# Explicit ring slots for the last static weight chunks (second-layer modulation and attention output weights) and the matching load order

A Trainium2 kernel in raw Bass, reviewed for correctness before it was run.

## The reference

~~~python
import math
import jax, jax.numpy as jnp
from jax import lax
import numpy as np
D_MODEL = 1024
BATCH = 1
SEQ = 128
DEPTH = 2
DEC_BATCH = 1
DEC_SEQ = 256
PAST_LEN = 128
GRID_W = 64
N_EVEN = (DEPTH + 1) // 2
N_ODD = DEPTH // 2
N_MOD = 6
EPS = 1e-6
SSD_HEADDIM = 64
SSD_HEADS = D_MODEL // SSD_HEADDIM
D_SSD = SSD_HEADS * SSD_HEADDIM
SSD_GROUPS = 4
SSD_STATE = 128
SSD_CHUNK = 128
CONV_W = 5
CONV_CH = D_SSD + 2 * SSD_GROUPS * SSD_STATE
D_SGU = D_MODEL
SGU_GROUPS = 4
SGU_GDIM = D_SGU // SGU_GROUPS
SGU_CHUNK = 128
IN_COLS = D_SSD + CONV_CH + 2 * SSD_HEADS + 2 * D_SGU
MLA_HEADS = 8
Q_RANK = 384
KV_RANK = 256
QK_NOPE = 128
QK_ROPE = 64
V_HEAD = 128
QK_DIM = QK_NOPE + QK_ROPE
ROPE_AXIS = QK_ROPE // 2
ROPE_THETA = 10000.0
Q_BLOCK = 128
D_FF = 2816
N_EXPERTS = 8
TOP_K = 2
MOE_BLOCK = 128
kernel_name = 'hybrid_ssd_sgu_mla_dit_step'
def rms_norm(x):
    xf = x.astype(jnp.float32)
    return (xf * lax.rsqrt(jnp.mean(xf * xf, axis=-1, keepdims=True) + EPS)).astype(x.dtype)
def modulate(x, shift, scale):
    return rms_norm(x) * (1 + scale) + shift
def decay_matrix(cs):
    t = cs.shape[-1]
    lower = jnp.tril(jnp.ones((t, t), dtype=bool))
    return jnp.exp(jnp.where(lower, cs[..., :, None] - cs[..., None, :], -jnp.inf))
def ssd_scan(x, dt, a, bm, cm, init_state):
    f32 = jnp.float32
    b, l, h, p = x.shape
    nc = l // SSD_CHUNK
    hpg = h // SSD_GROUPS
    xc = (x.astype(f32) * dt[..., None]).reshape(b, nc, SSD_CHUNK, h, p)
    ac = jnp.moveaxis((dt * a).reshape(b, nc, SSD_CHUNK, h), 3, 1)
    a_cs = jnp.cumsum(ac, axis=-1)
    bc = bm.astype(f32).reshape(b, nc, SSD_CHUNK, SSD_GROUPS, SSD_STATE)
    cc = cm.astype(f32).reshape(b, nc, SSD_CHUNK, SSD_GROUPS, SSD_STATE)
    cb = jnp.repeat(jnp.einsum('bclgn,bcsgn->bcgls', cc, bc), hpg, axis=2)
    y_diag = jnp.einsum('bchls,bhcls,bcshp->bclhp', cb, decay_matrix(a_cs), xc)
    b_h = jnp.repeat(bc, hpg, axis=3)
    c_h = jnp.repeat(cc, hpg, axis=3)
    decay_to_end = jnp.exp(a_cs[..., -1:] - a_cs)
    chunk_states = jnp.einsum('bclhn,bhcl,bclhp->bchpn', b_h, decay_to_end, xc)
    chunk_states = jnp.concatenate([init_state.astype(f32)[:, None], chunk_states], axis=1)
    chunk_cs = jnp.cumsum(jnp.pad(a_cs[..., -1], ((0, 0), (0, 0), (1, 0))), axis=-1)
    states = jnp.einsum('bhzc,bchpn->bzhpn', decay_matrix(chunk_cs), chunk_states)
    y_off = jnp.einsum('bclhn,bchpn,bhcl->bclhp', c_h, states[:, :-1], jnp.exp(a_cs))
    y = (y_diag + y_off).reshape(b, l, h, p).astype(x.dtype)
    return y, states[:, -1].astype(init_state.dtype)
def centred_dwconv(x, w, bias):
    k = w.shape[0]
    pad = k // 2
    l = x.shape[1]
    xp = jnp.pad(x, ((0, 0), (pad, pad), (0, 0)))
    return sum(xp[:, i:i + l] * w[i] for i in range(k)) + bias
def spatial_gating(u, v, sgu_norm, w_sp, b_sp):
    b, l, _ = v.shape
    nc = l // SGU_CHUNK
    vb = (rms_norm(v) * sgu_norm).reshape(b, nc, SGU_CHUNK, SGU_GROUPS, SGU_GDIM)
    sv = jnp.einsum('gts,bcsgd->bctgd', w_sp, vb) + b_sp.T[:, :, None]
    return u * sv.reshape(b, l, D_SGU)
def ssd_sgu_mixer(h, init_state, w_in, conv_w, conv_b, dt_bias, a_log, d_skip, ssd_norm,
                  sgu_norm, w_sp, b_sp, w_out):
    b, l, _ = h.shape
    i1 = D_SSD
    i2 = i1 + CONV_CH
    i3 = i2 + 2 * SSD_HEADS
    i4 = i3 + D_SGU
    z, xbc, dt_raw, u, v = jnp.split(h @ w_in, [i1, i2, i3, i4], axis=-1)
    xbc = jax.nn.silu(centred_dwconv(xbc, conv_w, conv_b))
    xs, bm, cm = jnp.split(xbc, [D_SSD, D_SSD + SSD_GROUPS * SSD_STATE], axis=-1)
    xs = xs.reshape(b, l, SSD_HEADS, SSD_HEADDIM)
    bm = bm.reshape(b, l, SSD_GROUPS, SSD_STATE)
    cm = cm.reshape(b, l, SSD_GROUPS, SSD_STATE)
    dt = jax.nn.softplus(dt_raw.astype(jnp.float32).reshape(b, l, 2, SSD_HEADS) + dt_bias.astype(jnp.float32))
    a = -jnp.exp(a_log.astype(jnp.float32))
    y_f, s_f = ssd_scan(xs, dt[:, :, 0], a[0], bm, cm, init_state[:, 0])
    y_b, s_b = ssd_scan(xs[:, ::-1], dt[:, ::-1, 1], a[1], bm[:, ::-1], cm[:, ::-1], init_state[:, 1])
    y = y_f + y_b[:, ::-1] + xs * d_skip[:, None]
    y = rms_norm(y.reshape(b, l, D_SSD) * jax.nn.silu(z)) * ssd_norm
    y_sgu = spatial_gating(u, v, sgu_norm, w_sp, b_sp)
    out = jnp.concatenate([y, y_sgu], axis=-1) @ w_out
    return out, jnp.stack([s_f, s_b], axis=1)
def rope_rotate(x, ang):
    m = ang.shape[-1]
    cos = jnp.cos(ang)[:, None, :].astype(x.dtype)
    sin = jnp.sin(ang)[:, None, :].astype(x.dtype)
    x1, x2 = x[..., :m], x[..., m:]
    return jnp.concatenate([x1 * cos - x2 * sin, x1 * sin + x2 * cos], axis=-1)
def axial_rope(x):
    l = x.shape[1]
    rows = l // GRID_W
    row = jnp.repeat(jnp.arange(rows), GRID_W).astype(jnp.float32)
    col = jnp.tile(jnp.arange(GRID_W), rows).astype(jnp.float32)
    inv = ROPE_THETA ** (-jnp.arange(0, ROPE_AXIS, 2, dtype=jnp.float32) / ROPE_AXIS)
    xr = x[..., QK_NOPE:QK_NOPE + ROPE_AXIS]
    xc = x[..., QK_NOPE + ROPE_AXIS:]
    return jnp.concatenate([x[..., :QK_NOPE], rope_rotate(xr, row[:, None] * inv),
                            rope_rotate(xc, col[:, None] * inv)], axis=-1)
def mla_queries(h, w_dq, q_a_norm, w_uq, q_norm):
    b, l, _ = h.shape
    q = (rms_norm(h @ w_dq) * q_a_norm) @ w_uq
    return rms_norm(q.reshape(b, l, MLA_HEADS, QK_DIM)) * q_norm
def mla_compress_kv(h, w_dkv, kv_a_norm):
    kv_a = h @ w_dkv
    return rms_norm(kv_a[..., :KV_RANK]) * kv_a_norm, kv_a[..., KV_RANK:]
def mla_expand_kv(c_kv, k_pe, w_ukv, k_norm):
    b, l, _ = c_kv.shape
    kv = (c_kv @ w_ukv).reshape(b, l, MLA_HEADS, QK_NOPE + V_HEAD)
    k = jnp.concatenate([kv[..., :QK_NOPE],
                         jnp.broadcast_to(k_pe[:, :, None, :], (b, l, MLA_HEADS, QK_ROPE))], axis=-1)
    return rms_norm(k) * k_norm, kv[..., QK_NOPE:]
def attention(q, k, v):
    b, lq, h, dh = q.shape
    nb = lq // Q_BLOCK
    qb = jnp.moveaxis(q.reshape(b, nb, Q_BLOCK, h, dh), 1, 0)
    scale = dh ** -0.5
    def one_block(qi):
        s = jnp.einsum('bqhd,bkhd->bhqk', qi, k, preferred_element_type=jnp.float32) * scale
        p = jax.nn.softmax(s, axis=-1).astype(v.dtype)
        return jnp.einsum('bhqk,bkhd->bqhd', p, v)
    o = lax.map(one_block, qb)
    return jnp.moveaxis(o, 0, 1).reshape(b, lq, h, v.shape[-1])
def mla_output(o, w_o):
    b, l = o.shape[:2]
    return o.reshape(b, l, MLA_HEADS * V_HEAD) @ w_o
def swiglu(h, wg, wu, wd):
    return (jax.nn.silu(h @ wg) * (h @ wu)) @ wd
def moe_swiglu(h, w_router, wg, wu, wd):
    shp = h.shape
    t = h.reshape(-1, shp[-1])
    n_tok = t.shape[0]
    logits = jnp.einsum('td,de->te', t, w_router, preferred_element_type=jnp.float32)
    top_logit, top_e = lax.top_k(logits, TOP_K)
    gates = jax.nn.softmax(top_logit, axis=-1)
    n_assign = n_tok * TOP_K
    flat_e = top_e.reshape(-1)
    order = jnp.argsort(flat_e)
    e_sorted = flat_e[order]
    tok_sorted = order // TOP_K
    gate_sorted = gates.reshape(-1)[order]
    counts = jnp.bincount(flat_e, length=N_EXPERTS)
    padded = (counts + MOE_BLOCK - 1) // MOE_BLOCK * MOE_BLOCK
    pad_end = jnp.cumsum(padded)
    pad_start = pad_end - padded
    start = jnp.cumsum(counts) - counts
    dest = pad_start[e_sorted] + (jnp.arange(n_assign) - start[e_sorted])
    n_rows = -(-n_assign // MOE_BLOCK) * MOE_BLOCK + N_EXPERTS * MOE_BLOCK
    n_blocks = n_rows // MOE_BLOCK
    buf = jnp.zeros((n_rows, shp[-1]), t.dtype).at[dest].set(t[tok_sorted])
    block_e = jnp.minimum(jnp.searchsorted(pad_end, jnp.arange(n_blocks) * MOE_BLOCK, side='right'),
                          N_EXPERTS - 1)
    def expert_block(args):
        xb, e = args
        return (jax.nn.silu(xb @ wg[e]) * (xb @ wu[e])) @ wd[e]
    out = lax.map(expert_block, (buf.reshape(n_blocks, MOE_BLOCK, shp[-1]), block_e)).reshape(n_rows, shp[-1])
    y = jnp.zeros_like(t).at[tok_sorted].add(out[dest] * gate_sorted[:, None].astype(t.dtype))
    return y.reshape(shp)
def setup_inputs(seed: int = 0) -> dict:
    key = jax.random.key(seed)
    ks = iter(jax.random.split(key, 48))
    f32 = jnp.float32
    def nrm(shape, scale):
        return jax.random.normal(next(ks), shape, f32) * scale
    def gain(shape):
        return 1.0 + nrm(shape, 0.02)
    dt0 = jnp.exp(jax.random.uniform(next(ks), (N_EVEN, 2, SSD_HEADS), f32,
                                     minval=math.log(1e-3), maxval=math.log(1e-1)))
    dt_bias = dt0 + jnp.log(-jnp.expm1(-dt0))
    a_log = jnp.log(jax.random.uniform(next(ks), (N_EVEN, 2, SSD_HEADS), f32, minval=1.0, maxval=16.0))
    return {
        'x_prompt': nrm((BATCH, SEQ, D_MODEL), 1.0),
        'x_sample': nrm((DEC_BATCH, DEC_SEQ, D_MODEL), 1.0),
        'c': nrm((DEC_BATCH, D_MODEL), 1.0),
        'state_ssm': nrm((DEC_BATCH, N_EVEN, 2, SSD_HEADS, SSD_HEADDIM, SSD_STATE), 0.5),
        'cache_ckv': nrm((DEC_BATCH, N_ODD, PAST_LEN, KV_RANK), 1.0),
        'cache_kpe': nrm((DEC_BATCH, N_ODD, PAST_LEN, QK_ROPE), 1.0),
        'c_ctx': nrm((D_MODEL,), 1.0),
        'w_mod': nrm((DEPTH, D_MODEL, N_MOD * D_MODEL), 0.5 * D_MODEL ** -0.5),
        'b_mod': nrm((DEPTH, N_MOD * D_MODEL), 0.02),
        'w_in': nrm((N_EVEN, D_MODEL, IN_COLS), D_MODEL ** -0.5),
        'conv_w': nrm((N_EVEN, CONV_W, CONV_CH), CONV_W ** -0.5),
        'conv_b': nrm((N_EVEN, CONV_CH), 0.02),
        'dt_bias': dt_bias,
        'a_log': a_log,
        'd_skip': gain((N_EVEN, SSD_HEADS)),
        'ssd_norm': gain((N_EVEN, D_SSD)),
        'sgu_norm': gain((N_EVEN, D_SGU)),
        'w_sp': nrm((N_EVEN, SGU_GROUPS, SGU_CHUNK, SGU_CHUNK), SGU_CHUNK ** -0.5),
        'b_sp': gain((N_EVEN, SGU_GROUPS, SGU_CHUNK)),
        'w_out': nrm((N_EVEN, D_SSD + D_SGU, D_MODEL), (D_SSD + D_SGU) ** -0.5),
        'ffn_w_gate': nrm((N_EVEN, D_MODEL, D_FF), D_MODEL ** -0.5),
        'ffn_w_up': nrm((N_EVEN, D_MODEL, D_FF), D_MODEL ** -0.5),
        'ffn_w_down': nrm((N_EVEN, D_FF, D_MODEL), D_FF ** -0.5),
        'w_dq': nrm((N_ODD, D_MODEL, Q_RANK), D_MODEL ** -0.5),
        'q_a_norm': gain((N_ODD, Q_RANK)),
        'w_uq': nrm((N_ODD, Q_RANK, MLA_HEADS * QK_DIM), Q_RANK ** -0.5),
        'w_dkv': nrm((N_ODD, D_MODEL, KV_RANK + QK_ROPE), D_MODEL ** -0.5),
        'kv_a_norm': gain((N_ODD, KV_RANK)),
        'w_ukv': nrm((N_ODD, KV_RANK, MLA_HEADS * (QK_NOPE + V_HEAD)), KV_RANK ** -0.5),
        'q_norm': gain((N_ODD, QK_DIM)),
        'k_norm': gain((N_ODD, QK_DIM)),
        'w_o': nrm((N_ODD, MLA_HEADS * V_HEAD, D_MODEL), (MLA_HEADS * V_HEAD) ** -0.5),
        'router': nrm((N_ODD, D_MODEL, N_EXPERTS), D_MODEL ** -0.5),
        'moe_w_gate': nrm((N_ODD, N_EXPERTS, D_MODEL, D_FF), D_MODEL ** -0.5),
        'moe_w_up': nrm((N_ODD, N_EXPERTS, D_MODEL, D_FF), D_MODEL ** -0.5),
        'moe_w_down': nrm((N_ODD, N_EXPERTS, D_FF, D_MODEL), D_FF ** -0.5),
    }
def reference(x_prompt, x_sample, c, state_ssm, cache_ckv, cache_kpe, c_ctx, w_mod, b_mod,
              w_in, conv_w, conv_b, dt_bias, a_log, d_skip, ssd_norm, sgu_norm, w_sp, b_sp, w_out,
              ffn_w_gate, ffn_w_up, ffn_w_down,
              w_dq, q_a_norm, w_uq, w_dkv, kv_a_norm, w_ukv, q_norm, k_norm, w_o,
              router, moe_w_gate, moe_w_up, moe_w_down):
    xp, xs = x_prompt, x_sample
    silu_ctx = jax.nn.silu(c_ctx)
    silu_c = jax.nn.silu(c)
    new_ssm, new_ckv, new_kpe = [], [], []
    for i in range(DEPTH):
        j = i // 2
        mp = jnp.split(silu_ctx @ w_mod[i] + b_mod[i], N_MOD, axis=-1)
        ms = jnp.split((silu_c @ w_mod[i] + b_mod[i])[:, None, :], N_MOD, axis=-1)
        hp = modulate(xp, mp[0], mp[1])
        hs = modulate(xs, ms[0], ms[1])
        if i % 2 == 0:
            mix = (w_in[j], conv_w[j], conv_b[j], dt_bias[j], a_log[j], d_skip[j], ssd_norm[j],
                   sgu_norm[j], w_sp[j], b_sp[j], w_out[j])
            zero_state = jnp.zeros((xp.shape[0], 2, SSD_HEADS, SSD_HEADDIM, SSD_STATE), xp.dtype)
            op, ctx_state = ssd_sgu_mixer(hp, zero_state, *mix)
            os_, _ = ssd_sgu_mixer(hs, state_ssm[:, j], *mix)
            new_ssm.append(ctx_state)
        else:
            qp = mla_queries(hp, w_dq[j], q_a_norm[j], w_uq[j], q_norm[j])
            ckv_p, kpe_p = mla_compress_kv(hp, w_dkv[j], kv_a_norm[j])
            kp, vp = mla_expand_kv(ckv_p, kpe_p, w_ukv[j], k_norm[j])
            op = mla_output(attention(qp, kp, vp), w_o[j])
            new_ckv.append(ckv_p)
            new_kpe.append(kpe_p)
            qs = axial_rope(mla_queries(hs, w_dq[j], q_a_norm[j], w_uq[j], q_norm[j]))
            ckv_s, kpe_s = mla_compress_kv(hs, w_dkv[j], kv_a_norm[j])
            ks_, vs_ = mla_expand_kv(ckv_s, kpe_s, w_ukv[j], k_norm[j])
            kc, vc = mla_expand_kv(cache_ckv[:, j], cache_kpe[:, j], w_ukv[j], k_norm[j])
            os_ = mla_output(attention(qs, jnp.concatenate([kc, axial_rope(ks_)], axis=1),
                                       jnp.concatenate([vc, vs_], axis=1)), w_o[j])
        xp = xp + mp[2] * op
        xs = xs + ms[2] * os_
        hp = modulate(xp, mp[3], mp[4])
        hs = modulate(xs, ms[3], ms[4])
        if i % 2 == 0:
            fp = swiglu(hp, ffn_w_gate[j], ffn_w_up[j], ffn_w_down[j])
            fs = swiglu(hs, ffn_w_gate[j], ffn_w_up[j], ffn_w_down[j])
        else:
            fp = moe_swiglu(hp, router[j], moe_w_gate[j], moe_w_up[j], moe_w_down[j])
            fs = moe_swiglu(hs, router[j], moe_w_gate[j], moe_w_up[j], moe_w_down[j])
        xp = xp + mp[5] * fp
        xs = xs + ms[5] * fs
    new_state_ssm = jnp.stack(new_ssm, axis=1)
    new_cache_ckv = jnp.stack(new_ckv, axis=1)
    new_cache_kpe = jnp.stack(new_kpe, axis=1)
    return (xp, xs, new_state_ssm, new_cache_ckv, new_cache_kpe)
_drawn_inputs = setup_inputs
def setup_inputs(seed=0):
    import zlib
    import numpy as np
    out = dict(_drawn_inputs(seed))
    spreads = {}
    factors = {'cache_ckv': 2.901,
     'cache_kpe': 6.518,
     'd_skip': 8.0,
     'ssd_norm': 8.0,
     'sgu_norm': 8.0,
     'b_sp': 8.0,
     'q_a_norm': 8.0,
     'kv_a_norm': 2.783,
     'q_norm': 8.0,
     'k_norm': 8.0}
    for name, (base, spread) in spreads.items():
        noise = np.random.default_rng([zlib.crc32(name.encode()), seed]).standard_normal(out[name].shape)
        drawn = base * np.exp(spread * noise) if base else spread * noise
        out[name] = __import__('jax').numpy.asarray(drawn.astype(out[name].dtype))
    for name, factor in factors.items():
        out[name] = (out[name] * factor).astype(out[name].dtype)
    return out
~~~

## The kernel before

This version passed the check below.

Parts that the change does not touch are left out, as marked.

~~~python
from collections import namedtuple
from contextlib import ExitStack
import numpy as np
import concourse.bass as bass
from concourse import mybir
F32 = mybir.dt.float32
I32 = mybir.dt.int32
U32 = mybir.dt.uint32
ACT = mybir.ActivationFunctionType
ALU = mybir.AluOpType
AXX = mybir.AxisListType.X
P = 128
D = 1024
KT = D // P
NT = 3
TOK = NT * P
LAT = 2 * P
EPS = 1e-6
NMOD = 6 * KT
HEADS, HD, GROUPS, STATE = 16, 64, 4, 128
HPG = HEADS // GROUPS
CCT = 16
CW = 5
PAD = CW // 2
RAW = PAD + P + PAD + LAT + PAD
CVW = RAW - 2 * PAD
TOK0 = [0, P + PAD, 2 * P + PAD]
SGRP, SGD = 4, 256
MH, QR, KVR, NOPE, ROPE, VH = 8, 384, 256, 128, 64, 128
QK = NOPE + ROPE
KTILES = 4
FF = 2816
FT = FF // P
NDN = FT // 2
NE = 8
GRID_W = 64
RING = 4
SLOT = 4096
BANKS = 8
G_OF = [2, 3, 4, 5, 6, 8, 12]
WIDTHS = [32 * g for g in G_OF]
NPIECE, PGROUPS = 3, 4
NGROUP = NPIECE * PGROUPS
QD = D // 4
HTOK = 192
PAIRS = 11
NW = len(WIDTHS) - 1
MRING = 14
MSLOT = 2048
NJ = [256, 256, 192]
ROWS = 2 * TOK
MOST = [12, 4, 12, 6, 12, 5, 8, 4]
NP = [-(-m // PGROUPS) for m in MOST]
UNITS = [-(-m // 2) for m in MOST]
NOROW = 16384.0
NLATE = NGROUP - PGROUPS
SPARSE = [0, 2, 4, 6]
Halves = namedtuple("Halves", "name half last w x w_sums x_sums first out mid ends gated junk")
LIKELY = [192, 64, 160, 64, 128, 96, 96, 96]
PAGE = 256
HEAD_SLOT = {64: 0, 96: 16, 128: 48, 160: 80, 192: 112, 256: 164, 384: 48}
GU = [(2 * j, 2) for j in range(10)] + [(20, 1), (21, 1)]
GU_LAST = [f0 + n - 1 for f0, n in GU]
DN = [(dp, fh) for dp in range(4) for fh in range(2)]
FH = FT // 2
def constants():
# ... lines 67 to 78 left out
    return np.concatenate([eye, upper, lower, np.ones((P, P), np.float32),
                           lower - eye, upper - eye]
                          + tabs + [np.stack([(i % 32 == s) for s in range(32)] + [32 * g + i % 32 for g in range(PGROUPS)], axis=1).astype(np.float32),
                             np.tile(8.0 ** np.arange(NE), (P, 1)).astype(np.float32),
                             np.tile(np.arange(P), (P, 1)).astype(np.float32),
                             (32 * late + i[:, None] % 32).astype(np.float32),
                             (PGROUPS * (32 * late + i[:, None] % 32) + i[:, None] // 32).astype(np.float32),
                             np.where(i == 0, PGROUPS * ROWS, NOROW)[:, None].astype(np.float32)],
                          axis=1).astype(np.float32)
def hybrid_trunk(nc, x_prompt, x_sample, c, state_ssm, cache_ckv, cache_kpe, c_ctx, w_mod, b_mod,
                 w_in, conv_w, conv_b, dt_bias, a_log, d_skip, ssd_norm, sgu_norm, w_sp, b_sp, w_out,
                 ffn_w_gate, ffn_w_up, ffn_w_down, w_dq, q_a_norm, w_uq, w_dkv, kv_a_norm, w_ukv,
                 q_norm, k_norm, w_o, router, moe_w_gate, moe_w_up, moe_w_down,
                 y_prompt, y_sample, new_state, new_ckv, new_kpe):
    ctx = ExitStack()
    with ctx:
        def sb(name, shape, dt=F32):
            return ctx.enter_context(nc.sbuf_tensor(name, shape, dt))
        def sem(name):
            return ctx.enter_context(nc.semaphore(name))
        ring = sb("ring", [P, RING, SLOT])
        X = sb("X", [P, NT, D])
        HTXN = sb("HTXN", [P, 2 * KT * TOK])
        HT = HTXN[:, 0:KT * TOK].rearrange("p (k t) -> p k t", k=KT)
        XN = HTXN[:, KT * TOK:].rearrange("p (t d) -> p t d", t=NT)
        consts_np = constants()
        CST = sb("CST", [P, consts_np.shape[1]])
# ... lines 106 to 118 left out
        GB = sb("GB", [P, 2, D])
# ... lines 120 to 123 left out
        MOE_ARENA = 14592
        ARENA_SLOTS = 6
        ARENA = MOE_ARENA + ARENA_SLOTS * MSLOT
# ... lines 127 to 149 left out
        CV = cv_a.rearrange("p (c t) -> p c t", c=CCT)
# ... lines 151 to 153 left out
        Z, U, V = (a.rearrange("p (t d) -> p t d", t=NT) for a in (z_a, u_a, v_a))
        XS = V
        BT = bt_a.rearrange("p (t n) -> p t n", t=NT)
        W = w_a.rearrange("p (b n) -> p b n", b=2)
        EW = w_a[:, 0:1024].rearrange("p (b n) -> p b n", b=2)
        CD = w_a[:, 1024:2048].rearrange("p (b n) -> p b n", b=2)
# ... lines 160 to 163 left out
        Y = XN
        cst = cv_a[:, 0:2048].rearrange("p (d i n) -> p d i n", d=2, i=KT)
        off = cv_a[:, 2048:3072].rearrange("p (b n) -> p b n", b=2)
        YT = cv_a[:, 0:2 * KT * TOK].rearrange("p (k t) -> p k t", k=2 * KT)
# ... lines 168 to 175 left out
        DSUM = FH * P
# ... lines 177 to 184 left out
        def half_stages(part):
# ... lines 186 to 189 left out
            OSUM, OX = KT * P, KT * HTOK
# ... lines 191 to 208 left out
        VV = v4_a.rearrange("p (k n) -> p k n", k=KTILES)
# ... lines 210 to 214 left out
        KQN = kq_v[:, :, 0:D].rearrange("p b (h n) -> p b h n", h=MH)
        KQR = kq_v[:, :, D:].rearrange("p b (h n) -> p b h n", h=MH)
# ... lines 217 to 226 left out
        PR = kq_a[:, 0:4 * TOK].rearrange("p (b n) -> p b n", b=4)
        PT = [xn_a[:, 768 * n:768 * n + 768].rearrange("p (k q) -> p k q", k=3) for n in range(4)]
# ... lines 229 to 231 left out
        OT = HT
# ... lines 233 to 247 left out
        PS = yt_a[:, 0:NT * P].rearrange("p (t s) -> p t s", t=NT)
# ... lines 249 to 252 left out
        in_arena = [arena[:, MOE_ARENA + n * MSLOT:MOE_ARENA + (n + 1) * MSLOT] for n in range(ARENA_SLOTS)]
        in_ring = [ring_a[:, n * MSLOT:(n + 1) * MSLOT] for n in range(RING * SLOT // MSLOT)]
        small = sb("small", [P, 8 * 96])
        dtx, dtu, dtw, dtv, dtA, csn, tot, ecs = (small[:, 96 * n:96 * (n + 1)] for n in range(8))
# ... lines 257 to 289 left out
        BANK2 = [ctx.enter_context(nc.psum_tensor(f"banks{n}", [P, 1024], F32)) for n in range(BANKS // 2)]
        PSUM = [BANK2[b // 2][:, 512 * (b % 2):512 * (b % 2) + 512] for b in range(BANKS)]
        def sems(*names):
            return [sem(n) for n in names]
        ring_full = [sem(f"ring_full{s}") for s in range(RING)]
        mslot_full = [sem(f"mslot_full{s}") for s in range(MRING)]
        bank_full = [sem(f"bank_full{b}") for b in range(BANKS)]
# ... lines 297 to 307 left out
        dt_arg, dt_exp, dt_w, dt_ln, dt_ready, dta_ready = sems("dt_arg", "dt_exp", "dt_w", "dt_ln", "dt_ready", "dta_ready")
        cs_ready, end_ready, ex_ready = sems("cs_ready", "end_ready", "ex_ready")
        dtden_ready, xde_ready, st_upd = sems("dtden_ready", "xde_ready", "st_upd")
        y_begun, r_ready, rf_ready, cd_ready, wm_ready, y_ready, yn_ready = sems("y_begun", "r_ready", "rf_ready", "cd_ready", "wm_ready", "y_ready", "yn_ready")
        qa_ready, ckv_ready, kq_ready, kpe_ready = sems("qa_ready", "ckv_ready", "kq_ready", "kpe_ready")
        wsum_ready, xsum_ready, first_ready, silu_ready, hidden_ready = sems(
            "wsum_ready", "xsum_ready", "first_ready", "silu_ready", "hidden_ready")
        w_summed, x_summed, first_copied = ({s: sem(f"{what}_{s}") for s in "xod"} for what in ("w_summed", "x_summed", "first_copied"))
        raw_filled, w_parts = sems("raw_filled", "w_parts")
        act_gated, dve_gated = ({s: sem(f"{what}_{s}") for s in "od"} for what in ("act_gated", "dve_gated"))
        act_ready, xe_ready, y_gated_ready, tokens_full, gate_ready = sems(
            "act_ready", "xe_ready", "y_gated_ready", "tokens_full", "gate_ready")
        mx_ready, pr_ready = sems("mx_ready", "pr_ready")
        ctx_exp, ctx_ready, x_half = sems("ctx_exp", "ctx_ready", "x_half")
        ex8_arg, ex8_ready, sel_ready, route_ready = sems("ex8_arg", "ex8_ready", "sel_ready", "route_ready")
        ps_ready, moe_used, h2_turned = sems("ps_ready", "moe_used", "h2_turned")
        junk_read = sem("junk_read")
        dest_ready, out_ready, order_ready, x_filled = sems("dest_ready", "out_ready", "order_ready", "x_filled")
        xe_written, y_written = sems("xe_written", "y_written")
        early_loaded, late_loaded = sems("early0", "early1", "early2"), sems("late0", "late1", "late2")
        y_filled, = sems("y_filled")
        xrow_loaded, late_read, late_written, line_ready = sems("xrow_loaded", "late_read", "late_written", "line_ready")
        MOD_ORDER = [0, 2, 1, 3]
        MOD_GROUP = {"scan": [(0, j) for j in range(4, 10)],
                     "ffn": [(0, 10), (0, 11)] + [(1, j) for j in range(5)],
                     "mla": [(1, j) for j in range(5, 10)],
                     "late": [(1, 10), (1, 11)]}
        MOD_READY = {(0, 2): 2, (0, 5): 3, (1, 2): 4, (1, 5): 5}
        SCAN_MODS = {0: 4, 1: 5, 2: 6, 4: 7, 6: 8, 8: 9}
        def kmaj(w):
            return w.rearrange("(k p) n -> p k n", p=P)
        chunks, where, released = [], {}, {}
        full_at = [0] * RING
        def chunk(label, *parts):
            s = len(chunks) % RING
            full_at[s] += 16 * len(parts)
            where[label] = (s, full_at[s])
            chunks.append((label, parts))
        def mod_chunk(layer, j):
            chunk(("mod", layer, j), (0, kmaj(w_mod[layer])[:, :, 512 * j:512 * j + 512]))
        def ff_chunks(label, wg, wu, wd):
            for j, (f0, n) in enumerate(GU):
                chunk((label, "gu", j), (0, kmaj(wg)[:, :, P * f0:P * (f0 + n)]),
                      (2048, kmaj(wu)[:, :, P * f0:P * (f0 + n)]))
                if label == "ffn" and j < 5:
                    mod_chunk(1, j)
            for dp, fh in DN:
                chunk((label, "dn", dp, fh), (0, kmaj(wd)[:, FH * fh:FH * (fh + 1), 256 * dp:256 * dp + 256]))
        win = kmaj(w_in[0])
        for j in range(4):
            for first in ((0, 2) if j == 0 else ()):
                mod_chunk(0, first)
            k0 = 4 if j == 0 else 0
            chunk(("xbc", j), (512 * k0, win[:, k0:, D + 512 * j:D + 512 * j + 512]))
            for behind in ((1, 3) if j == 0 else ()):
                mod_chunk(0, behind)
        V0 = D + 2048 + 32 + D
        for name, c0 in (("v", V0), ("u", V0 - D), ("z", 0)):
            for j in range(2):
                chunk((name, j), (0, win[:, :, c0 + 512 * j:c0 + 512 * j + 512]))
        for j in range(4, 10):
            mod_chunk(0, j)
        for j in range(4):
            chunk(("wout", j), (0, kmaj(w_out[0])[:, :, 256 * j:256 * j + 256]))
        for j in (10, 11):
            mod_chunk(0, j)
        ff_chunks("ffn", ffn_w_gate[0], ffn_w_up[0], ffn_w_down[0])
        chunk("ukv", (0, kmaj(w_ukv[0])))
        mod_chunk(1, 5)
        chunk("dkv", (0, kmaj(w_dkv[0])))
        chunk("dq", (0, kmaj(w_dq[0])))
        for j in (1, 0):
            chunk(("uq", j), (0, kmaj(w_uq[0])[:, :, 768 * j:768 * j + 768]))
        for j in (6, 7, 8, 9):
            mod_chunk(1, j)
        for j in range(2):
            chunk(("wo", j), (0, kmaj(w_o[0])[:, :, 512 * j:512 * j + 512]))
        for j in (10, 11):
            mod_chunk(1, j)
        STATIC = len(chunks)
        last_places = [n % RING for n in range(STATIC - RING, STATIC)]
        mslot = ([in_arena[2], in_arena[5], in_arena[1], in_arena[0]] + [in_ring[2 * s + half] for s in last_places for half in range(2)]
                 + [in_arena[3], in_arena[4]])
        def part(label, k, n, at=0):
            return ring[:, where[label][0], at:at + k * n].rearrange("p (k n) -> p k n", k=k)
        def pair_chunks(j):
            return [("ffn", "gu", i) for i, (f0, _) in enumerate(GU) if f0 // 2 == j]
        def quarter_w(n, f, k):
            label = pair_chunks(n // 2)[-f]
            wide = GU[label[2]][1]
            w = part(label, KT, wide * P, 2048 * (n % 2))
            at = P * f if wide == 2 else 0
            return w[:, 4 * k:4 * k + 4, at:at + P]
        fed, spread, down = half_stages(part)
        FED = (CCT - 4) // 2
        def quarter_x(k, t):
            return HT[:, 4 * k:4 * k + 4, HTOK * t:HTOK * t + HTOK]
        fills, place, turn = [0] * BANKS, {}, [0]
        def filled(label):
            b, n = place[label]
            return bank_full[b], n
        def drained(label):
            b, n = place[label]
            return bank_free[b], n
        MOE_AT, moe_fills = {}, [0] * (BANKS // 2)
        def give(e, labels, pairs):
            for label, b in zip(labels, pairs):
                moe_fills[b] += 1
                MOE_AT[label, e] = (b, moe_fills[b])
        def give_banks():
            quad = (0, 1, 2, 3)
            for e, units in enumerate(UNITS):
# ... lines 420 to 435 left out
        TOKEN_BANKS = give_banks()
# ... lines 437 to 453 left out
        LAST = NE - 1
        MOE_CHUNKS = ([("gu", j, k) for j in range(3) for k in range(KT)]
                      + [("d", j, cp) for j in range(3) for cp in range(NJ[j] // 64)])
        PER = len(MOE_CHUNKS)
# ... lines 458 to 470 left out
        ACT_TURNS = [(j, u, e) for e in range(NE) for j in range(3) for u in units_in_order(e)]
        X_TURNS = [(i, e) for e in range(NE) for i in range(NP[e])]
# ... lines 473 to 480 left out
        TILES = [("k", 3), ("k", 0), ("k", 1), ("k", 2), ("q", 0), ("q", 1), ("q", 2)]
        HEAD_TILES = [(2 * hp + hh, t) for hp in range(MH // 2) for t in (1, 2) for hh in range(2)]
        HEAD_PAIRS = len(HEAD_TILES) // 2
        GATE_ROWS = {1: [(0, 0, 3), (0, 1, 0)], 2: [(1, 0, 0)], 3: [(1, 1, 3)]}
        CTX_OUT = {3: [(0, 0, 3)], 4: [(0, 3, 5)], 5: [(0, 5, 8)], 6: [(1, 0, 2)], 7: [(1, 2, 5)], 8: [(1, 5, 8)]}
        TURNS = [(t, g) for t in range(NT) for g in range(GROUPS)]
        w_release, sq_at = {}, {}
        ROOTS = ([("n", 0), "v", ("y", 0), ("y", 1), ("y", 2), ("n", 1), ("n", 2), ("kq", 0), "ckv", "qa"]
                 + [("kq", i) for i in range(1, 7)] + [("n", 3, t) for t in range(NT)])
        PARTED_NORMS = (1, 2)
# ... lines 491 to 494 left out
        x_rows = nc.dram_tensor("expert_rows", [2 * ROWS + TOK, D], F32, kind="Internal").ap()
        y_rows = nc.dram_tensor("expert_out", [2 * ROWS + TOK, D], F32, kind="Internal").ap()
# ... lines 497 to 505 left out
        def _(pe):
            mm, tp = nc.tensor.matmul, nc.tensor.transpose
            def fill(label, bank=None):
                if bank is None and turn[0] % BANKS == held_bank[0]:
                    turn[0] += 1
                b = turn[0] % BANKS if bank is None else bank
                turn[0] += bank is None
                fills[b] += 1
                place[label] = (b, fills[b])
# ... lines 515 to 517 left out
            def landed(label):
                pe.wait_ge(ring_full[where[label][0]], where[label][1])
            held_bank = [None]
            used = [0]
            def used_amid(label, last):
                used[0] += 1
                last.then_inc(chunk_used, 1)
                released[label] = (chunk_used, used[0])
            def keep_awake(bank, n):
                for _ in range(n):
                    mm(bank[:, 0:2 * P], ident, CST[:, 0:2 * P], start=True, stop=True)
            def blocks(label, sources, ready=None, n=0, at=None):
                bank, full = fill(label, at)
                if ready is not None:
                    keep_awake(bank, n)
                    pe.wait_ge(*ready)
# ... lines 534 to 583 left out
            def mod_rows(layer, j, at=None, n=0):
                label = ("mod", layer, j)
                bank, full = fill(("mr", layer, j), at)
                keep_awake(bank, n)
# ... lines 588 to 592 left out
                last.then_inc(full, 1)
                released[label] = filled(("mr", layer, j))
            def mod_columns(layer, j, at=None):
                pe.wait_ge(*drained(("mr", layer, j)))
# ... lines 597 to 601 left out
            def mod_grouped(name, layer, j):
                label, group = ("mod", layer, j), MOD_GROUP[name]
                n = group.index((layer, j))
                landed(label)
# ... lines 606 to 617 left out
                else:
                    last.then_inc(bank_full[held_bank[0]], 1)
                    released[label] = filled(("mr", name))
            def mod_group_columns(name, at=None):
                pe.wait_ge(*drained(("mr", name)))
# ... lines 623 to 639 left out
            def token_major(name, label, lhs, kt, width):
                landed(label)
                w = part(label, kt, width)
                for t in range(NT):
# ... lines 644 to 646 left out
                    last.then_inc(full, 1)
                released[label] = filled((name, NT - 1))
            pe.wait_ge(sv_ready, 1)
            def first_rows(half):
# ... lines 651 to 682 left out
            for m, (bank, full) in enumerate(begun):
                for k in range(4, KT):
                    last = mm(bank[:, 0:TOK], w[:, k, m * P:(m + 1) * P], HT[:, k, :], start=False, stop=(k == KT - 1))
                last.then_inc(full, 1)
            released[("xbc", 0)] = filled(("xbc", 3, "p"))
            pe.wait_ge(wsp_loaded, 16)
            blocks("wsp", [praw[:, 2 + g, :] for g in range(SGRP)])
            for j in range(1, 4):
                landed(("xbc", j))
                for n in (2 * j - 2, 2 * j - 1):
# ... lines 693 to 696 left out
                    summed_halves(fed, n)
                released[("xbc", j)] = filled(("xboth", 2 * j - 1))
                if j == 2:
                    pe.wait_ge(small_loaded, 16 * 15)
# ... lines 701 to 743 left out
            def z_tile(j, t):
# ... lines 745 to 750 left out
                last.then_inc(full, 1)
                released[("z", j)] = filled((("z", j, "p"), t))
            for t in range(NT):
                z_tile(0, t)
# ... lines 755 to 838 left out
            summed_halves(spread, 0)
            released[("wout", 0)] = filled(("oboth", 0))
            summed_halves(spread, 1)
            released[("wout", 1)] = filled(("oboth", 1))
            turned_halves(spread, 0)
            for n in (2, 3):
# ... lines 845 to 850 left out
                summed_halves(spread, n)
                released[("wout", n)] = filled(("oboth" if n == 2 else "oends", n))
            mod_grouped("ffn", 0, 10)
            turned_halves(spread, 3)
# ... lines 855 to 880 left out
            for j in range(PAIRS):
# ... lines 882 to 892 left out
                for label in pair_chunks(j):
                    released[label] = filled(("both", 2 * j + 1))
                if j < 5:
                    mod_grouped("ffn", 1, j)
# ... lines 897 to 912 left out
            for k in range(2):
                released[("ffn", "dn", 0, k)] = filled(("dboth", 0))
                released[("ffn", "dn", 1, k)] = filled(("dboth", 1))
            turned_halves(down, 0)
            for n in (2, 3):
# ... lines 918 to 927 left out
                for k in range(2):
                    released[("ffn", "dn", n, k)] = filled(("dboth" if n == 2 else "dends", n))
            def expand(i, js=range(4)):
                kind, t = TILES[i]
                if kind == "k":
# ... lines 933 to 936 left out
                    for j in js:
# ... lines 938 to 940 left out
                        last.then_inc(full, 1)
                    released["ukv"] = filled(("kv", t, js[-1]))
                else:
                    pe.wait_ge(*drained(("qaT", t)))
                    for j in range(4):
# ... lines 946 to 951 left out
                        last.then_inc(full, 1)
                        released[("uq", j // 2)] = filled(("q", t, j))
            expand(0, [0])
            turned_halves(down, 3)
# ... lines 956 to 1013 left out
            score_banks = [[place["s", 2 * pair + hh][0] for hh in range(2)] for pair in range(2)]
            rest = [b % BANKS for b in range(turn[0], turn[0] + BANKS) if b % BANKS not in score_banks[0] + score_banks[1]]
            mod_group_columns("mla", rest[0])
            for b in range(2):
# ... lines 1018 to 1035 left out
            def attention_out(t, j, k0, k1, at=None):
                if k0 == 0:
                    if t < 2:
                        landed(("wo", j))
                    fill(("wo", t, j), at)
                b, n = place["wo", t, j]
                w = part(("wo", j), KT, 512)
                for k in range(k0, k1):
                    last = mm(PSUM[b][:, :], OT[:, k, t * P:(t + 1) * P], w[:, k, :], start=(k == 0), stop=(k == KT - 1))
                if k1 == KT:
                    last.then_inc(bank_full[b], 1)
                    released[("wo", j)] = filled(("wo", t, j))
            def context_out(step):
                for j, k0, k1 in CTX_OUT.get(step, ()):
                    if (j, k0) == (0, 0):
                        for b in range(2):
                            pe.wait_ge(*drained(("co", b)))
                    attention_out(0, j, k0, k1, rest[0])
            for i in range(HEAD_PAIRS):
                if i % 2 == 0 and i > 0:
                    values(i // 2 - 1)
                for s, half, at in GATE_ROWS.get(i, ()):
                    pe.wait_ge(mod_ready, MOD_READY[1, 2])
                    gate_half(1, 2, 2, s, half, rest[at])
# ... lines 1060 to 1249 left out
            ORDER = [2, 1, 0, 3, 4, 5, 6]
            BODIES = [(e, v) for e in range(NE) for v in ORDER if v == 0 or G_OF[v - 1] < MOST[e]]
# ... lines 1252 to 1261 left out
            def go_to(e, at, ahead, following):
# ... lines 1263 to 1268 left out
                for n, v in enumerate(order[:-1]):
                    test = pe.br_eq(variant, v, on_true=body_of(e, v), on_false=f"{at}_not{n + 1}")
                    if n == 0 and ahead is not None:
                        test.branch_hint(ahead)
                    nc.switch_body(f"{at}_not{n + 1}", valid_engines=[mybir.EngineType.PE])
# ... lines 1274 to 1281 left out
        def _(act):
# ... lines 1283 to 1405 left out
            act.dma_start(wdt[:, :, :], win[:, :, 3072:3104]).then_inc(small_loaded, 16)
            act.dma_start(wrt[:, :, :], kmaj(router[0])).then_inc(small_loaded, 16)
            def conv_silu(ct):
                act.wait_ge(conv_done, ct + 1)
# ... lines 1410 to 1612 left out
            for n in range(len(HEAD_TILES)):
# ... lines 1614 to 1624 left out
                if n % 2 == 1:
                    for s, half, _ in GATE_ROWS.get(n // 2, ()):
                        gate_half(s, half)
            root_ahead()
# ... lines 1629 to 1680 left out
        def _(dve):
# ... lines 1682 to 1722 left out
            def add_group_bias(name, scales, ready):
# ... lines 1724 to 1734 left out
                for layer, i in scales:
                    sc = modT[:, layer, i * KT:(i + 1) * KT, :]
                    last = v.tensor_scalar(sc, sc, 1.0, None, ALU.add)
                if not scales:
                    last = dve.nop()
                last.then_inc(mod_ready, 1)
# ... lines 1741 to 1970 left out
            add_group_bias("scan", ((0, 4),), 2)
            dve.wait_ge(ring_full[where["wout", 0][0]], where["wout", 0][1])
            halves_of_weights(spread, 0)
            for t in range(NT):
# ... lines 1975 to 1987 left out
            for n in range(4):
                if n < 3:
                    dve.wait_ge(ring_full[where["wout", n + 1][0]], where["wout", n + 1][1])
                    halves_of_weights(spread, n + 1)
                if n >= 2:
# ... lines 1993 to 2002 left out
            def weight_sums(n):
                if n % 2 == 0:
                    for label in pair_chunks(n // 2):
                        dve.wait_ge(ring_full[where[label][0]], where[label][1])
                if n >= 3:
                    dve.wait_ge(*filled(("both", n - 3)))
# ... lines 2009 to 2042 left out
            for n in range(FT):
# ... lines 2044 to 2046 left out
                if n == FT - 2:
                    for k in range(2):
                        dve.wait_ge(ring_full[where["ffn", "dn", 0, k][0]], where["ffn", "dn", 0, k][1])
                    halves_of_weights(down, 0)
                if n % 2 == 1:
# ... lines 2052 to 2060 left out
            for n in range(4):
                if n < 3:
                    for k in range(2):
                        dve.wait_ge(ring_full[where["ffn", "dn", n + 1, k][0]], where["ffn", "dn", n + 1, k][1])
                    halves_of_weights(down, n + 1)
                if n >= 2:
# ... lines 2067 to 2076 left out
            def head_norm(i):
# ... lines 2078 to 2086 left out
                last = v.tensor_tensor(KQR[:, b, :, :], KQR[:, b, :, :], r8.broadcast_to([P, MH, ROPE]), ALU.mult)
                if t not in (1, 2):
                    last.then_inc(kq_ready, 1)
                    return
# ... lines 2091 to 2150 left out
            def attention_added(t, j):
                dve.wait_ge(*filled(("wo", t, j)))
                if (t, j) == (0, 0):
                    for s in range(2):
# ... lines 2155 to 2157 left out
                o = wo_tmp if t == 0 else ftmp[:, j, :]
                v.tensor_tensor(o, bank_of(("wo", t, j))[:, :], GB[:, min(t, 1), n0:n0 + 512], ALU.mult).then_inc(drained(("wo", t, j))[0], 1)
                dve.wait_ge(*drained(("wo", t, j)))
                x = X[:, t, n0:n0 + 512]
                last = v.tensor_tensor(x, x, o, ALU.add)
# ... lines 2163 to 2381 left out
        def _(pool):
# ... lines 2383 to 2404 left out
            for n in range(FED):
                label = ("xbc", 1 + n // 2)
                pool.wait_ge(ring_full[where[label][0]], where[label][1])
                if n >= 2:
                    pool.wait_ge(*filled(("xboth", n - 2)))
# ... lines 2410 to 2457 left out
            def write_late_rows(e):
                for i in range(NP[e]):
                    pool.wait_ge(*moe_drained(("y", i), e))
                if e > 0:
                    pool.wait_ge(y_written, 64 * e)
                    pool.wait_ge(late_written, late_writes(e - 1))
                y = yt_a.rearrange("p (g n) -> p g n", g=NGROUP)
                for g in range(plain(e), MOST[e]):
                    g_.indirect_dma_start(y_lines, late_line_of(e, g), y[:, g, :], None,
                                          bounds_check=4 * (2 * ROWS + TOK) - 1, oob_is_err=False).then_inc(late_written, 16)
            pool.wait_ge(line_ready, 1)
            pool.wait_ge(x_filled, 32 * (1 + ROWS // TOK))
            pool.wait_ge(xe_written, 16 * 2 * NT)
            for e in SPARSE:
                if e + 2 < NE:
                    read_late_rows(e + 2)
                write_late_rows(e)
            pool.wait_ge(out_ready, 1)
            pool.wait_ge(*x_turned(0, LAST))
            pool.wait_ge(y_written, 64 * LAST)
            pool.wait_ge(late_written, late_writes(LAST - 1))
            for t in range(NT):
                gather_out(early_y, t, 0, early_loaded[t])
            for u in range(UNITS[LAST]):
                pool.wait_ge(*moe_filled(("h", 2, u), LAST))
            for t in range(NT):
                gather_out(late_y, t, 1, late_loaded[t])
        @block.sync
        def _(sp):
            def load(n):
                label, parts = chunks[n]
                s = n % RING
                if n >= RING:
                    sp.wait_ge(*released[chunks[n - RING][0]])
                for at, src in parts:
                    k, w = src.shape[1], src.shape[2]
                    sp.dma_start(ring[:, s, at:at + k * w].rearrange("p (k n) -> p k n", k=k), src).then_inc(ring_full[s], 16)
            load(0)
            sp.dma_start(X[:, 0, :], x_prompt[0]).then_inc(x_loaded, 16)
            sp.dma_start(X[:, 1:3, :], x_sample[0].rearrange("(t p) d -> p t d", p=P)).then_inc(x_loaded, 16)
            load(1)
            sp.dma_start(part(("xbc", 0), KT, 512)[:, 0:4, :], win[:, 0:4, D:D + 512]).then_inc(xbc_begun, 16)
            for n in (3, 4, 2, 5):
                load(n)
            sp.dma_start(praw[:, 2:6, :], w_sp[0].rearrange("g t s -> t g s")).then_inc(wsp_loaded, 16)
            first_v = [l for l, _ in chunks].index(("v", 0))
            for n in range(RING + 2, first_v):
                load(n)
            sp.wait_ge(*filled("wsp"))
            sp.dma_start(st_raw, state_ssm[0, 0].rearrange("d (i hh) q n -> (hh q) d i n", hh=2)).then_inc(st_loaded, 16)
            for k in range(2):
                sp.dma_start(y_rows[TOK * k:TOK * k + P], x_prompt[0]).then_inc(y_filled, 16)
                sp.dma_start(y_rows[TOK * k + P:TOK * k + TOK], x_sample[0]).then_inc(y_filled, 16)
            for at in range(ROWS, 2 * ROWS + TOK, TOK):
                sp.dma_start(x_rows[at:at + P], x_prompt[0]).then_inc(x_filled, 16)
                sp.dma_start(x_rows[at + P:at + TOK], x_sample[0]).then_inc(x_filled, 16)
            mid_scan = [l for l, _ in chunks].index(("mod", 0, 7))
            for n in range(first_v, mid_scan):
                load(n)
            for d in range(2):
                sp.wait_ge(*drained(("cst", d, 0)))
                sp.wait_ge(*drained(("cst", d, 1)))
                sp.dma_start(new_state[0, 0, d].rearrange("(i hh) q n -> (hh q) i n", hh=2), cst[:, d, :, :]).then_inc(state_out, 16)
            first_mla, second_uq, first_uq = ([l for l, _ in chunks].index(l) for l in ("ukv", ("uq", 1), ("uq", 0)))
            for n in range(mid_scan, first_mla):
                load(n)
            sp.wait_ge(*filled(("dboth", 2)))
            sp.dma_start(ckv[:, 3, :], cache_ckv[0, 0]).then_inc(cache_loaded, 16)
            sp.dma_start(kpe[:, 3, :], cache_kpe[0, 0]).then_inc(cache_loaded, 16)
            for n in [*range(first_mla, second_uq), first_uq, first_uq + 1]:
                load(n)
            sp.wait_ge(ckv_ready, 3)
            sp.dma_start(new_ckv[0, 0], ckv[:, 0, :]).then_inc(kv_out, 16)
            sp.dma_start(new_kpe[0, 0], kpe[:, 0, :]).then_inc(kv_out, 16)
            for n in [first_uq + 2, second_uq, *range(first_uq + 3, STATIC)]:
                load(n)
            turn_at = [0]
            def moe_load(n):
                p, (kind, j, hk) = n // PER, MOE_CHUNKS[n % PER]
                e = turn_at[p]
                slot, full = mslot[n % MRING], mslot_full[n % MRING]
                if kind == "d":
                    src = moe_w_down[0, bass.ds(e, 1), 1024 * j:1024 * j + NJ[j] // 32 * P, :]
                    src = src.rearrange("a (p c) n -> p (a c) n", p=P)[:, 2 * hk:2 * hk + 2, :]
                    sp.dma_start(slot[:, 0:2 * D].rearrange("p (k n) -> p k n", k=2), src).then_inc(full, 16)
                    return
                width = 4 * NJ[j]
                for half, w in enumerate((moe_w_gate, moe_w_up)):
                    src = w[0, bass.ds(e, 1), :, 1024 * j:1024 * j + width].rearrange("a (c p) n -> p (a c) n", p=P)[:, hk, :]
                    sp.dma_start(slot[:, width * half:width * half + width], src).then_inc(full, 16)
            sp.wait_ge(kv_out, 32)
            sp.wait_ge(*filled(("co", 1)))
            for n in range(3):
                moe_load(n)
            sp.wait_ge(*filled(("pT", len(HEAD_TILES) - 1)))
            moe_load(3)
            for n in range(4, MRING - 2):
                if n % 2 == 0:
                    sp.wait_ge(*released[chunks[STATIC - RING + (n - 4) // 2][0]])
                moe_load(n)
            sp.wait_ge(*drained(("mc", "late")))
            for n in range(MRING - 2, MRING):
                moe_load(n)
            sp.wait_ge(x_filled, 32 * (1 + ROWS // TOK))
            sp.wait_ge(y_filled, 64)
            sp.wait_ge(xe_written, 16 * 2 * NT)
            for q in range(2):
                sp.wait_ge(*filled(("ga0", q)))
            def quarter(rows, at, groups, q):
                return rows[bass.ds(at, 32 * groups), QD * q:QD * q + QD].rearrange("(g t) n -> t g n", t=32)
            for q in range(4):
                sp.dma_start(xrow[32 * q:32 * q + 32, PGROUPS:MOST[0], :],
                             x_rows[PGROUPS * 32:MOST[0] * 32, QD * q:QD * q + QD].rearrange("(g t) n -> t g n", t=32)).then_inc(xrow_loaded, 16)
            sp.wait_ge(order_ready, 2)
            base_of = [0]
            for p in range(1, NE):
                turn_at.append(sp.value_load(order_i[0:1, p:p + 1], min_val=0, max_val=NE - 1))
                base_of.append(sp.value_load(base_i[0:1, p:p + 1], min_val=0, max_val=ROWS))
            def write_rows(e):
                for i in range(NP[e]):
                    sp.wait_ge(*moe_drained(("y", i), e))
                if e > 0:
                    sp.wait_ge(y_written, 64 * e)
                    sp.wait_ge(late_written, late_writes(e - 1))
                y = xrow if e % 2 else yt_a.rearrange("p (g n) -> p g n", g=NGROUP)
                for q in range(4):
                    sp.dma_start(quarter(y_rows, base_of[e], plain(e), q), y[32 * q:32 * q + 32, 0:plain(e), :]).then_inc(y_written, 16)
            def read_rows(e):
                sp.wait_ge(*x_turned(NP[e - 1] - 1, e - 1))
                for q in range(4):
# ... lines 2588 to 2615 left out
_INS = ['x_prompt', 'x_sample', 'c', 'state_ssm', 'cache_ckv', 'cache_kpe', 'c_ctx', 'w_mod', 'b_mod',
        'w_in', 'conv_w', 'conv_b', 'dt_bias', 'a_log', 'd_skip', 'ssd_norm', 'sgu_norm', 'w_sp', 'b_sp', 'w_out',
        'ffn_w_gate', 'ffn_w_up', 'ffn_w_down', 'w_dq', 'q_a_norm', 'w_uq', 'w_dkv', 'kv_a_norm', 'w_ukv',
        'q_norm', 'k_norm', 'w_o', 'router', 'moe_w_gate', 'moe_w_up', 'moe_w_down']
_OUTS = [((1, 128, 1024), 'float32'), ((1, 256, 1024), 'float32'), ((1, 1, 2, 16, 64, 128), 'float32'),
         ((1, 1, 128, 256), 'float32'), ((1, 1, 128, 64), 'float32')]
def kernel(**inputs):
# ... lines 2623 to 2628 left out
    for name in _INS:
        a = _np.ascontiguousarray(inputs[name])
        arrays[f"in_{name}_dram"] = a
        args.append(nc.dram_tensor(f"in_{name}_dram", a.shape, _mybir.dt.from_np(a.dtype), kind="ExternalInput").ap())
    for i, (shape, dtype) in enumerate(_OUTS):
        dt = _mybir.dt.from_np(_np.dtype(dtype))
        args.append(nc.dram_tensor(f"out_{i}_dram", shape, dt, kind="ExternalOutput").ap())
# ... lines 2636 to 2639 left out
~~~

## The change

The weight ring no longer has to place chunk n in slot n % RING. `chunk` takes an optional slot and records which label held that slot before, so `load` waits for the right release. The late second-layer modulation chunks alternate between slots 2 and 3, and the two attention output weights get slots 1 and 0, so in their slots they no longer follow modulation chunks. The sync engine's load order and the expert slots that reuse the ring are adapted to the new placement.

~~~diff
--- before.py
+++ after.py
@@ -335,17 +335,18 @@
         MOD_READY = {(0, 2): 2, (0, 5): 3, (1, 2): 4, (1, 5): 5}
         SCAN_MODS = {0: 4, 1: 5, 2: 6, 4: 7, 6: 8, 8: 9}
         def kmaj(w):
             return w.rearrange("(k p) n -> p k n", p=P)
-        chunks, where, released = [], {}, {}
+        chunks, where, released, held_before, latest = [], {}, {}, {}, {}
         full_at = [0] * RING
-        def chunk(label, *parts):
-            s = len(chunks) % RING
+        def chunk(label, *parts, slot=None):
+            s = len(chunks) % RING if slot is None else slot
+            held_before[label], latest[s] = latest.get(s), label
             full_at[s] += 16 * len(parts)
             where[label] = (s, full_at[s])
             chunks.append((label, parts))
-        def mod_chunk(layer, j):
-            chunk(("mod", layer, j), (0, kmaj(w_mod[layer])[:, :, 512 * j:512 * j + 512]))
+        def mod_chunk(layer, j, slot=None):
+            chunk(("mod", layer, j), (0, kmaj(w_mod[layer])[:, :, 512 * j:512 * j + 512]), slot=slot)
         def ff_chunks(label, wg, wu, wd):
             for j, (f0, n) in enumerate(GU):
                 chunk((label, "gu", j), (0, kmaj(wg)[:, :, P * f0:P * (f0 + n)]),
                       (2048, kmaj(wu)[:, :, P * f0:P * (f0 + n)]))
@@ -377,16 +378,17 @@
         chunk("dkv", (0, kmaj(w_dkv[0])))
         chunk("dq", (0, kmaj(w_dq[0])))
         for j in (1, 0):
             chunk(("uq", j), (0, kmaj(w_uq[0])[:, :, 768 * j:768 * j + 768]))
-        for j in (6, 7, 8, 9):
-            mod_chunk(1, j)
+        for j in range(6, 10):
+            mod_chunk(1, j, 2 + j % 2)
         for j in range(2):
-            chunk(("wo", j), (0, kmaj(w_o[0])[:, :, 512 * j:512 * j + 512]))
+            chunk(("wo", j), (0, kmaj(w_o[0])[:, :, 512 * j:512 * j + 512]), slot=1 - j)
         for j in (10, 11):
-            mod_chunk(1, j)
+            mod_chunk(1, j, 2 + j % 2)
         STATIC = len(chunks)
-        last_places = [n % RING for n in range(STATIC - RING, STATIC)]
+        last_labels = [("wo", 0), ("wo", 1), ("mod", 1, 10), ("mod", 1, 11)]
+        last_places = [where[label][0] for label in last_labels]
         mslot = ([in_arena[2], in_arena[5], in_arena[1], in_arena[0]] + [in_ring[2 * s + half] for s in last_places for half in range(2)]
                  + [in_arena[3], in_arena[4]])
         def part(label, k, n, at=0):
             return ring[:, where[label][0], at:at + k * n].rearrange("p (k n) -> p k n", k=k)
@@ -2485,11 +2487,11 @@
         @block.sync
         def _(sp):
             def load(n):
                 label, parts = chunks[n]
-                s = n % RING
-                if n >= RING:
-                    sp.wait_ge(*released[chunks[n - RING][0]])
+                s = where[label][0]
+                if held_before[label] is not None:
+                    sp.wait_ge(*released[held_before[label]])
                 for at, src in parts:
                     k, w = src.shape[1], src.shape[2]
                     sp.dma_start(ring[:, s, at:at + k * w].rearrange("p (k n) -> p k n", k=k), src).then_inc(ring_full[s], 16)
             load(0)
@@ -2528,9 +2530,9 @@
                 load(n)
             sp.wait_ge(ckv_ready, 3)
             sp.dma_start(new_ckv[0, 0], ckv[:, 0, :]).then_inc(kv_out, 16)
             sp.dma_start(new_kpe[0, 0], kpe[:, 0, :]).then_inc(kv_out, 16)
-            for n in [first_uq + 2, second_uq, *range(first_uq + 3, STATIC)]:
+            for n in [first_uq + 2, first_uq + 3, second_uq, *range(first_uq + 4, STATIC)]:
                 load(n)
             turn_at = [0]
             def moe_load(n):
                 p, (kind, j, hk) = n // PER, MOE_CHUNKS[n % PER]
@@ -2552,9 +2554,9 @@
             sp.wait_ge(*filled(("pT", len(HEAD_TILES) - 1)))
             moe_load(3)
             for n in range(4, MRING - 2):
                 if n % 2 == 0:
-                    sp.wait_ge(*released[chunks[STATIC - RING + (n - 4) // 2][0]])
+                    sp.wait_ge(*released[last_labels[(n - 4) // 2]])
                 moe_load(n)
             sp.wait_ge(*drained(("mc", "late")))
             for n in range(MRING - 2, MRING):
                 moe_load(n)
~~~

## The check

The check is the build for the chip, then a run in the instruction-level simulator with its race detector on. The run must end, and the outputs must be finite and agree with the reference within bounds. The ways it can end:

A. it passes
B. a data race: two accesses to the same memory (SBUF, PSUM or DRAM) that nothing orders, a PSUM bank conflict among them
C. a semaphore race: a wait that different increments can meet, or an increment or clear that is not ordered with a wait and can change what the wait sees
D. deadlock or hang: instructions wait on each other for ever, whether the build finds the cycle, the simulator stops, or the run times out
E. NaN or inf turns up in an output or on the way
F. wrong values: finite, but they differ from the reference by more than the check allows
G. a read of memory that was never written or still holds another tile's data, or an access out of bounds
H. the build refuses the kernel: no space, an operand or instruction that the hardware rules do not allow, or a check of the builder such as low-precision accumulation
I. the chip stops the program with an error

## The review, before the run

**Chunk indices.** The first loop gives 0–7, with `("xbc", 0)` at 2. The v/u/z chunks are 8–13, modulation 4–9 is 14–19, `wout` is 20–23, and modulation 10 and 11 are 24 and 25. `ff_chunks` adds 12 + 5 + 8, which is 26–50. Then come ukv 51, mod(1,5) 52, dkv 53, dq 54, uq1 55, uq0 56, mod(1,6..9) 57–60, wo0 and wo1 61–62, mod(1,10) and mod(1,11) 63–64. STATIC is 65.

**Slots and previous holders.** Everything through 56 keeps n % 4: ukv 3, mod(1,5) 0, dkv 1, dq 2, uq1 3, uq0 0. For these, `held_before` equals the old `chunks[n - RING]`. The new placements are:
- mod(1,6): slot 2, after dq.
- mod(1,7): slot 3, after uq1.
- mod(1,8): slot 2, after mod(1,6).
- mod(1,9): slot 3, after mod(1,7).
- wo0: slot 1, after dkv.
- wo1: slot 0, after uq0.
- mod(1,10): slot 2, after mod(1,8).
- mod(1,11): slot 3, after mod(1,9).

**Load order, the least trusted place.** `held_before` follows the order of the `chunk` calls, but the sync engine does not load in that order. `second_uq` is 55 and `first_uq` is 56. The first batch is 51, 52, 53, 54, 56, 57. The second is `[first_uq + 2, first_uq + 3, second_uq, *range(first_uq + 4, STATIC)]`, which is 58, 59, 55, 60 to 64.

Load 58 is mod(1,7) in slot 3. Its previous holder by declaration is uq1, so `sp.wait_ge(*released[held_before[label]])` waits on `released[("uq", 1)]`. The last assignment of that entry is `released[("uq", j // 2)] = filled(("q", t, j))` at t = 2, j = 3, the last query projection that uses uq1. Load 55, which brings uq1 in, sits two places later in the same in-order sync stream.

**Counts on slot 3.** Through ukv, `full_at[3]` is nine single-part chunks (144), gu8 with two parts (32) and dn, dn, ukv (48), so 224. uq1 needs 240 and mod(1,7) needs 256. With sync stopped at load 58, `ring_full[3]` stays at 224. The tensor engine needs uq1 for j = 2 and 3 of the first query tile, so it never gets past that point. The count in `bank_full` is that exact fill, raised only by the tensor engine in program order, so no other increment can satisfy the wait. If the tensor engine asks for mod(1,7) first, it is stuck as well.

The old order was safe. Chunk 58 was in slot 2 and waited only for dq. Chunk 55 then waited for ukv, and 59 waited for uq1 after 55 had been issued.

**Checked and safe**
- Load 57 now waits for dq instead of dkv, before `sp.wait_ge(ckv_ready, 3)`. dq is already loaded, and its release does not depend on the sync engine's later cache output.
- wo0 after dkv and wo1 after uq0 wait on releases whose loads are already issued.
- Early loads 3, 4, 2, 5 have no inversion: slot 0 of chunk 4 waits for chunk 0, slot 1 of chunk 5 for chunk 1, and 2 and 3 have no holder.
- `part` and `landed` take slot and count from `where`, so readers follow the new placement.
- `last_labels` gives `last_places` = [1, 0, 2, 3]. The expert loads wait on the same labels in the same order, two half-slots each, and the four slots are distinct.
- Shapes, dtypes and arithmetic are unchanged, and every slot holds 4096 columns. No overwrite occurs before the stall, because every issued load has its release wait.

**Chances:** A 4, B 1, C 1, D 91, E 0, F 1, G 1, H 1, I 0.

Forecast: D.

## The result

The version deadlocked.

~~~text
DeadlockException: Deadlock detected!
simulate(): machine quiescent with 51 timeline(s) still parked — deadlock:
  core 0 I-2819: parked on DeviceAcquire { device: Engine { engine: PE, component: WAIT_STAGE }, role: OTHER, parts: DeviceParts { mask: 65535, mode: 0 } }
  core 0 I-2819: parked on SemWait { wait: SyncWait { sync_type: semaphore, id: 103, ant_name: Some("ring_full3"), wait_mode: sem_ge_imm, wait_value: Some(256), wait_reg: None }, receive_overhead_ns: 29 }
  core 0 I-2820: parked on DeviceAcquire { device: Engine { engine: PE, component: WAIT_STAGE }, role: OTHER, parts: DeviceParts { mask: 65535, mode: 0 } }
  core 0 I-2821: parked on DeviceAcquire { device: Engine { engine: PE, component: WAIT_STAGE }, role: OTHER, parts: DeviceParts { mask: 65535, mode: 0 } }
  core 0 I-2822: parked on DeviceAcquire { device: Engine { engine: PE, component: WAIT_STAGE }, role: OTHER, parts: DeviceParts { mask: 65535, mode: 0 } }
  core 0 I-2823: parked on DeviceAcquire { device: Engine { engine: PE, component: WAIT_STAGE }, role: OTHER, parts: DeviceParts { mask: 65535, mode: 0 } }
  core 0 I-2824: parked on DeviceAcquire { device: Engine { engine: PE, component: WAIT_STAGE }, role: OTHER, parts: DeviceParts { mask: 65535, mode: 0 } }
  core 0 I-2825: parked on DeviceAcquire { device: Engine { engine: PE, component: WAIT_STAGE }, role: OTHER, parts: DeviceParts { mask: 65535, mode: 0 } }
  core 0 I-2826: parked on DeviceAcquire { device: Engine { engine: PE, component: WAIT_STAGE }, role: OTHER, parts: DeviceParts { mask: 65535, mode: 0 } }
  core 0 I-44740: parked on SemWait { wait: SyncWait { sync_type: semaphore, id: 119, ant_name: Some("bank_full1"), wait_mode: sem_ge_imm, wait_value: Some(42), wait_reg: None }, receive_overhead_ns: 8 }
  core 0 I-44742: parked on DeviceAcquire { device: Engine { engine: Activation, component: WAIT_STAGE }, role: OTHER, parts: DeviceParts { mask: 65535, mode: 0 } }
  core 0 I-44744: parked on DeviceAcquire { device: Engine { engine: Activation, component: WAIT_STAGE }, role: OTHER, parts: DeviceParts { mask: 65535, mode: 0 } }
  core 0 I-46775: parked on SemWait { wait: SyncWait { sync_type: semaphore, id: 120, ant_name: Some("bank_full2"), wait_mode: sem_ge_imm, wait_value: Some(43), wait_reg: None }, receive_overhead_ns: 7 }
  core 0 I-46777: parked on DeviceAcquire { device: Engine { engine: DVE, component: WAIT_STAGE }, role: OTHER, parts: DeviceParts { mask: 65535, mode: 0 } }
[cut]
~~~

## The repair

A later version passed the same check. Against the failing version:

~~~diff
--- before.py
+++ after.py
@@ -374,23 +374,23 @@
             mod_chunk(0, j)
         ff_chunks("ffn", ffn_w_gate[0], ffn_w_up[0], ffn_w_down[0])
         chunk("ukv", (0, kmaj(w_ukv[0])))
         mod_chunk(1, 5)
         chunk("dkv", (0, kmaj(w_dkv[0])))
         chunk("dq", (0, kmaj(w_dq[0])))
         for j in (1, 0):
             chunk(("uq", j), (0, kmaj(w_uq[0])[:, :, 768 * j:768 * j + 768]))
         for j in range(6, 10):
-            mod_chunk(1, j, 2 + j % 2)
+            mod_chunk(1, j, 1 + j % 2)
         for j in range(2):
-            chunk(("wo", j), (0, kmaj(w_o[0])[:, :, 512 * j:512 * j + 512]), slot=1 - j)
+            chunk(("wo", j), (0, kmaj(w_o[0])[:, :, 512 * j:512 * j + 512]), slot=3 * j)
         for j in (10, 11):
-            mod_chunk(1, j, 2 + j % 2)
+            mod_chunk(1, j, 1 + j % 2)
         STATIC = len(chunks)
         last_labels = [("wo", 0), ("wo", 1), ("mod", 1, 10), ("mod", 1, 11)]
         last_places = [where[label][0] for label in last_labels]
         mslot = ([in_arena[2], in_arena[5], in_arena[1], in_arena[0]] + [in_ring[2 * s + half] for s in last_places for half in range(2)]
                  + [in_arena[3], in_arena[4]])
         def part(label, k, n, at=0):
             return ring[:, where[label][0], at:at + k * n].rearrange("p (k n) -> p k n", k=k)
         def pair_chunks(j):
             return [("ffn", "gu", i) for i, (f0, _) in enumerate(GU) if f0 // 2 == j]
~~~

## Why

**The fault.** Two lines disagree with each other; the load of 58 ahead of 55 was kept from before the change.

- `mod_chunk(1, j, 2 + j % 2)` for j = 7 puts mod(1,7) in slot 3. The chunk declared before it in that slot is uq1, so `held_before` names uq1.
- The load list `[first_uq + 2, first_uq + 3, second_uq, *range(first_uq + 4, STATIC)]` is 58, 59, 55, 60 and so on. Chunk 58 is mod(1,7) and chunk 55 is uq1, so the sync engine's stream has the new holder of the slot before the old one.

**Sync, in code order.** `load(58)` comes first, then `load(59)`, then `load(55)`. The first of these executes `sp.wait_ge(*released[held_before[label]])` on the release of uq1, which is a `bank_full` count that a query product raises. The engine that raises it is PE.

**PE, in code order.** The message shows PE parked on `ring_full3` at `wait_value: Some(256)`. The arithmetic names the chunk. Slot 3 holds nine single-part chunks before `gu` 8 (144). Then come `gu` 8 with two parts (176), two `dn` chunks and `ukv` (224), uq1 (240) and mod(1,7) (256). The wait is therefore `landed` for mod(1,7).

A wait for uq1 at 240 would have stopped PE first had it stood earlier, because with load 55 unissued the count cannot pass 224. So PE asks for mod(1,7) before the uq1 products.

**The circle.** Sync, at load 58, waits for PE's later uq1 products. PE, at the earlier mod(1,7) wait, waits for load 58. A second circle lies behind it: those products need uq1, whose load stands behind 58 in the sync stream. The entries on `bank_full1` and `bank_full2`, listed beside ACT and DVE entries, wait for counts that PE would raise, so they fit as consequences.

**The repair.** The load list is unchanged; only placement moves.

- `mod_chunk(1, j, 1 + j % 2)` for j = 6 to 9 removes the fault. mod(1,6) follows dkv in slot 1 and mod(1,7) follows dq in slot 2, as before the change. mod(1,8) follows mod(1,6), and mod(1,9) follows mod(1,7). Load 58's slot wait is then on dq, and uq1's is on ukv.
- `slot=3 * j` gives wo0 slot 0 after uq0 and wo1 slot 3 after uq1. The uq1 wait is now at load 62, after load 55 has been issued.
- The same `1 + j % 2` for j = 10 and 11 breaks no circle itself. It keeps the last four chunks in distinct slots: `last_places` becomes [0, 3, 1, 2]. Left at `2 + j % 2`, mod(1,11) would share slot 3 with wo1.

This is a cure: the backward dependency is gone and no wait was dropped.

**Reordering the loads alone.** Putting load 55 ahead of 58 would remove the second circle only. mod(1,7) would still wait for uq1 products that PE issues after its mod(1,7) wait. This follows from the message but was not run.

**Not settled.** The tool list is cut and names no entry as sync's, so the place where sync stopped is read from the code. The PE lines that interleave the modulation group with the query products are left out; their order is deduced from the 256. The repair's three changed lines were not run separately.

## On a chip

The same hang is to be expected on a chip, because the waits are unsatisfiable from program order alone and no timing can resolve them. The Trainium skill's page "Debugging Trainium Hangs" lists unsatisfiable dependencies or semaphore waits as a cause of kernel hangs; no chip run is shown.

## The review in hindsight

The review was right. The deciding step was to set declaration order against load order: "`held_before` follows the order of the `chunk` calls, but the sync engine does not load in that order." It then listed 58, 59, 55 and saw that load 58 waits for a release that needs load 55.

Its slot 3 count of 256 for mod(1,7) is the value in the message; 224 and 240 are not shown there.

One point was left open, without error: which wait PE reaches first. It first said of uq1 that the tensor engine "never gets past that point", and gave "If the tensor engine asks for mod(1,7) first, it is stuck as well" as the alternative. The run took the alternative. The kept load order, with chunk 58 ahead of 55, already hinted that PE wants mod(1,7) before uq1. That point matters for the repair, since it means that moving the uq1 load alone would leave a circle.

## What to carry to other kernels

When a buffer ring goes from implicit to explicit placement, list for each slot the order in which chunks are declared and the order in which they are loaded. A load that waits for its slot's previous holder must come after that holder's load in the same in-order stream. Check the consumer too: it must be able to finish with the old holder before it waits for the new one. After that, check that later code which reuses the final slots still sees each slot once.
